# A change to a kernel

A Trainium2 kernel in raw Bass. Each change is traced through the code before it is run; then its result is given, and at the end why.

## The inputs

From the reference program:

~~~python
D_MODEL = 1024
BATCH = 1
SEQ = 512
DEPTH = 1
HEAD_DIM = 64
ROPE_THETA = 10000.0
RMS_EPS = 1e-6
NEG_INF = -1e30
Q_BLOCK = 64
A_HEADS = 8
IDX_HEADS = 8
IDX_DIM = 32
DSA_TOPK_MAX = 256
B_HEADS = 8
B_KV_HEADS = 2
B_GROUP = B_HEADS // B_KV_HEADS
CMP_LEN = 32
CMP_STRIDE = 16
CMP_HIDDEN = 128
SLC_LEN = 64
SLC_TOPN = 16
WINDOW = 512
N_GROUPS = 4
EXPERTS_PER_GROUP = 8
N_EXPERTS = N_GROUPS * EXPERTS_PER_GROUP
TOP_K_INNER = 2
D_EXPERT = 256
MOE_BLOCK = 256
IN_SPLITS = (A_HEADS * HEAD_DIM, HEAD_DIM, HEAD_DIM, IDX_HEADS * IDX_DIM, IDX_DIM, IDX_HEADS,
             B_HEADS * HEAD_DIM, 6 * B_KV_HEADS * HEAD_DIM, 3 * B_HEADS, D_MODEL, D_MODEL)
IN_WIDTH = sum(IN_SPLITS)
SPLIT_POINTS = tuple(int(v) for v in np.cumsum(IN_SPLITS)[:-1])
DEPTH_2 = 2
MIX_WIDTH = D_MODEL
ATT_WIDTH = MIX_WIDTH // 2
FOURIER_WIDTH = MIX_WIDTH - ATT_WIDTH
N_HEADS = 8
HEAD_DIM_2 = ATT_WIDTH // (2 * N_HEADS)
V_HEAD_DIM = 2 * HEAD_DIM_2
N_FGROUPS = 4
Q_BLOCK_2 = 128
def setup_inputs(seed=0):
    out = dict(first_inputs(seed))
    for name, value in second_inputs(seed + 1).items():
        if name != "x":
            out[name + "_2"] = value
    return out
def setup_inputs(seed=0):
    import zlib
    import numpy as np
    out = dict(_drawn_inputs(seed))
    spreads = {}
    factors = {'pe_k': 8.0,
     'b_group': 8.0,
     'b_expert': 8.0,
     'norm_final': 2.699,
     'ln_in_g_2': 5.126,
     'ln_in_b_2': 3.022,
     'subln_g_2': 38.45,
     'b_f_2': 34.529,
     'ln1_g_2': 3.953,
     'ln1_b_2': 3.587,
     'ln2_g_2': 3.871,
     'ln2_b_2': 10.131}
    for name, (base, spread) in spreads.items():
        noise = np.random.default_rng([zlib.crc32(name.encode()), seed]).standard_normal(out[name].shape)
        drawn = base * np.exp(spread * noise) if base else spread * noise
        out[name] = jnp.asarray(drawn.astype(out[name].dtype))
    for name, factor in factors.items():
        out[name] = (out[name] * factor).astype(out[name].dtype)
    return out
~~~

## The kernel

This version passes the check below. Parts that the changes do not touch are left out, as marked.

~~~python
from contextlib import ExitStack
import math
import numpy as np
import concourse.bass as bass
from concourse import mybir
F32 = mybir.dt.float32
F32R = mybir.dt.float32r
I32 = mybir.dt.int32
U32 = mybir.dt.uint32
ALU = mybir.AluOpType
ACT = mybir.ActivationFunctionType
AX = mybir.AxisListType.X
P = 128
S = 512
# ... lines 15 to 57 left out
class Chain:
    def __init__(self, e, sem, n=0):
        self.e, self.sem, self.n = e, sem, n
    def wait(self, back=0):
        if self.n > back:
            self.e.wait_ge(self.sem, self.n - back)
    def inc(self, inst):
        inst.then_inc(self.sem, 1)
        self.n += 1
# ... lines 67 to 71 left out
    chunks, at, twins = [], {}, {}
    def add(name, w, kt, ks, cols, cw, rows="(k p) n -> p k n"):
# ... lines 74 to 131 left out
    place, before, last, r = [], [], {}, 0
# ... lines 133 to 143 left out
def build_program(nc, io):
    with ExitStack() as ctx:
        sems = {}
        goes_on = {
# ... lines 148 to 163 left out
            "da_s": ("mg_v", 40), "da_hi": ("mg_x1", 8), "da_lo": ("n2_x", 8),
            "ff_s": ("tk", 99), "ff_u": ("rq_v", 0), "ff_h": ("cv", 10), "ff_l": ("ve0", 0),
# ... lines 166 to 174 left out
        def sem(name):
            name = goes_on.get(name, (name,))[0]
            if name not in sems:
                sems[name] = ctx.enter_context(nc.semaphore("s_" + name))
            return sems[name]
        def at(name, n=0):
            return sem(name), goes_on.get(name, (name, 0))[1] + n
# ... lines 182 to 379 left out
        FR = M.f(22, 512)
# ... lines 381 to 395 left out
        SA = M.f(11, 256)
# ... lines 397 to 490 left out
        def lo_to(e, n):
            while halved["lo"] < n:
# ... lines 493 to 497 left out
                e.tensor_tensor(flat(wlo[HX[i]], i), flat(raw[RX[i][0]], i), fr(flat(whi[HX[i]], i)), ALU.subtract).then_inc(sem("w_lo"), 1)
# ... lines 499 to 525 left out
        def gemm_tok(e, name, c0, xhi, xlo, kt, width, banks, free, after=None, tail=0, behind=None, head=0):
# ... lines 527 to 551 left out
        def gemm_feat(e, name, c0, xhi, xlo, kt, bs, free, after=None):
# ... lines 553 to 597 left out
        def turn_dve(e, u, t, hi, lo, banks):
            for g in range(2):
# ... lines 600 to 602 left out
                e.tensor_tensor(l, pv, fr(h), ALU.subtract).then_inc(sem("tr_lo"), 1)
# ... lines 604 to 628 left out
        def gained_lo(e, n, t, hi, lo):
            for g in ((0, 1) if t < 3 else (1, 0)):
# ... lines 631 to 637 left out
                e.tensor_tensor(l, EV[g].rearrange("p (k n) -> p k n", k=4), fr(h), ALU.subtract).then_inc(sem("tr_lo"), 1)
# ... lines 639 to 727 left out
        def gpsimd_constants(e):
            c = Chain(e, *at("const"))
# ... lines 730 to 816 left out
        def rope(e, c, x, nh, half, cs, sn, tm):
# ... lines 818 to 827 left out
            c.inc(e.tensor_tensor(x1, tmp[0], tmp[1], ALU.subtract))
# ... lines 829 to 874 left out
        def vector_index(e, i):
            if i == -1:
                proj_landed(e, 3)
                e.wait_ge(*at("rt", 22))
                c = Chain(e, *at("ix_rope"))
                rope(e, c, PJ[:, :, KI:KI + 32], 1, 16, CS[:, :, 0:32:2], SN[:, :, 0:32:2], TM)
                rope(e, c, PJ[:, :, QI:QI + 128], 4, 16, CS[:, :, 0:32:2], SN[:, :, 0:32:2], TM)
            if i == 1:
                rope(e, Chain(e, *at("ix_rope", 12)), PJ[:, :, QI + 128:QI + 256], 4, 16, CS[:, :, 0:32:2], SN[:, :, 0:32:2], TM)
# ... lines 884 to 900 left out
            if i == 13:
                e.wait_ge(*at("mc", 2))
                for qt in (1, 2, 3):
                    d = slice(qt * P, qt * P + P)
                    e.wait_ge(*at("ix_acc", 21 + qt))
                    e.tensor_tensor(AC[:, qt - 1, d], AC[:, qt - 1, d], Mc[:, 384:512], ALU.subtract).then_inc(sem("ix_acc"), 1)
# ... lines 907 to 1027 left out
        def gpsimd_block_masks(e):
# ... lines 1029 to 1033 left out
            c = Chain(e, *at("cm"))
# ... lines 1035 to 1041 left out
        def vector_block_scores(e):
            c = Chain(e, *at("cv"))
# ... lines 1044 to 1053 left out
            c.inc(e.tensor_tensor(SCf, SCf, cf(0).unsqueeze(2).broadcast_to([P, 32, 31]), ALU.subtract))
# ... lines 1055 to 1057 left out
        def vector_block_weights(e):
            c = Chain(e, *at("cv", 6))
# ... lines 1060 to 1159 left out
        def vector_proj(e):
            c = Chain(e, *at("rt"))
# ... lines 1162 to 1211 left out
        def gpsimd_proj(e):
# ... lines 1213 to 1224 left out
            c = Chain(e, *at("rp"))
# ... lines 1226 to 1365 left out
        def vector_attention(e):
            for p in range(2):
                att_turned(e, p)
            for i in range(NB + 6):
# ... lines 1370 to 1372 left out
                if pr is not None:
                    (oh, ol), r = att_o(pr)
                    e.wait_ge(*at("at_oh", pr + 1))
                    e.tensor_tensor(ol[:, r, :], bank[OBK][:, :], fr(oh[:, r, :]), ALU.subtract).then_inc(sem("at_ol"), 1)
# ... lines 1377 to 1466 left out
        def vector_merge(e):
            c0 = CH["branch"]
            for i in range(4):
# ... lines 1470 to 1473 left out
                for f in range(2):
                    k = 2 * i + f
                    c = Chain(e, *at("mg_v", 5 * k))
# ... lines 1477 to 1485 left out
                    c.inc(e.tensor_tensor(MTlo[:, k, :], MM[f][:, 0, :], fr(MThi[:, k, :]), ALU.subtract))
# ... lines 1487 to 1585 left out
        rv = Chain(None, *at("rv"))
# ... lines 1587 to 1598 left out
        def vector_route(e):
# ... lines 1600 to 1620 left out
            w = Chain(e, *at("wr_v"))
# ... lines 1622 to 1648 left out
            c.inc(e.tensor_tensor(dm, m2, m1, ALU.subtract))
            c.inc(e.tensor_tensor(r3(10, 4), gl, bc(gx, 4), ALU.subtract))
# ... lines 1651 to 1684 left out
        def vector_crowded(e):
# ... lines 1686 to 1702 left out
            c.inc(e.tensor_tensor(cex, cur, ovn, ALU.subtract))
# ... lines 1704 to 1771 left out
        def gpsimd_route(e):
            c = Chain(e, *at("rt_g"))
# ... lines 1774 to 2027 left out
        def vector_over(e, j):
            for g in range(2):
                h, l = [x[:, 4 * g:4 * g + 4, :] for x in XTO[j % 2]]
                e.wait_ge(*at("ov_th", 2 * j + g + 1))
                e.tensor_tensor(l, bank[4 + g][:, :].rearrange("p (k n) -> p k n", k=4), fr(h), ALU.subtract).then_inc(sem("ov_tl"), 1)
            for s in range(6):
                e.wait_ge(*at("ov_wh", 6 * j + s + 1))
                e.tensor_tensor(OWR[s % 2][1], OW[s % 2], fr(OWR[s % 2][0]), ALU.subtract).then_inc(sem("ov_wl"), 1)
                if s == 3:
# ... lines 2037 to 2039 left out
                    e.tensor_tensor(ATO[1], bank[6][:, 0:256].rearrange("p (k n) -> p k n", k=2), fr(ATO[0]), ALU.subtract).then_inc(sem("ov_al"), 1)
# ... lines 2041 to 2133 left out
        def gpsimd_second(e):
            c = Chain(e, *at("bo"))
# ... lines 2136 to 2267 left out
        def vector_job(e, l, j):
# ... lines 2269 to 2276 left out
            if kind == "Q":
                m = e.scalar_tensor_tensor(out=QT[1][:, n, :], in0=o[:, :], scalar=qsc[:, n:n + 1], in1=fr(QT[0][:, n, :]), op0=ALU.mult, op1=ALU.subtract)
            elif kind == "K":
                m = e.tensor_tensor(KT[1][:, n, :], o[:, :], fr(KT[0][:, n, :]), ALU.subtract)
            elif kind == "C":
                m = e.tensor_tensor(AB[1][:, n, :], o[:, :], fr(AB[0][:, n, :]), ALU.subtract)
            elif kind == "D":
                m = e.scalar_tensor_tensor(out=CTlo[:, 4 + n, :], in0=o[:, :], scalar=bfc[:, 4 + n:5 + n], in1=fr(CThi[:, 4 + n, :]), op0=ALU.add, op1=ALU.subtract)
# ... lines 2285 to 2440 left out
        def vector_normed(e, l, p):
            e.wait_ge(*at("n_h", 4 * l + p + 1))
            e.tensor_tensor(CTlo[:, p, :], OO[p % 2], fr(CThi[:, p, :]), ALU.subtract).then_inc(sem("n_l"), 1)
# ... lines 2444 to 2447 left out
        def vector_mixer(e, l):
            c0 = CH[f"mix{l}"]
            e.wait_ge(*at("lp", 16 * (l + 1)))
            c = Chain(e, *at("lam_v", 2 * l))
# ... lines 2452 to 2456 left out
            if l == 0:
                e.wait_ge(*at("bo", 12))
                t_ = Chain(e, *at("toe"))
# ... lines 2460 to 2462 left out
            for x in range(2):
                e.wait_ge(*at("qk0_h", 4 * l + x + 1))
                e.scalar_tensor_tensor(out=QT[1][:, x, :], in0=lb(l)[4 + x][:, :], scalar=qsc[:, x:x + 1], in1=fr(QT[0][:, x, :]),
                                       op0=ALU.mult, op1=ALU.subtract).then_inc(sem("qk0_l"), 1)
# ... lines 2467 to 2469 left out
            e.tensor_tensor(C1s[1], c1, fr(C1s[0]), ALU.subtract).then_inc(sem("spl"), 2)
            e.wait_ge(*at("spl_h", 2 * l + 2))
            e.tensor_tensor(wfR[1], wf, fr(wfR[0]), ALU.subtract).then_inc(sem("spl"), 2)
            e.wait_ge(*at("lam_x", l + 1))
            c.inc(e.tensor_tensor(lamb[:, 4:5], lamb[:, 3:4], lamb[:, 2:3], ALU.subtract))
            c.wait()
            e.tensor_scalar(lamb[:, 5:6], lamb[:, 4:5], -LAM[l], None, ALU.add).then_inc(sem("lam"), 1)
            for x in range(2, 4):
                e.wait_ge(*at("qk0_h", 4 * l + x + 1))
                e.tensor_tensor(KT[1][:, x - 2, :], lb(l)[4 + x][:, :], fr(KT[0][:, x - 2, :]), ALU.subtract).then_inc(sem("qk0_l"), 1)
            for cs in range(2):
                e.wait_ge(*at("w_h", 2 * l + cs + 1))
                e.tensor_tensor(WC[1][:, cs, :], lb(l)[4 + cs][:, :], fr(WC[0][:, cs, :]), ALU.subtract).then_inc(sem("w_l"), 1)
# ... lines 2483 to 2485 left out
            for s in range(NST + 3):
# ... lines 2487 to 2489 left out
                if 11 <= s < 15:
                    e.wait_ge(*at("uf_h", 4 * l + s - 10))
                    e.tensor_tensor(UF[1][:, s - 11, :], UU[:, s - 11, :], fr(UF[0][:, s - 11, :]), ALU.subtract).then_inc(sem("uf_l"), 1)
# ... lines 2493 to 2528 left out
        def gpsimd_mixer(e, l):
            c0 = CH[f"mix{l}"]
            for s in range(NST):
                if 1 <= s <= 12:
# ... lines 2533 to 2536 left out
                    e.tensor_tensor(flat(wlo[HX[i]], i), flat(raw[RX[i][0]], i), fr(flat(whi[HX[i]], i)), ALU.subtract).then_inc(sem("w_lo"), 1)
                if 9 <= s < 13:
                    g = s - 9
                    u = UU[:, g, :]
                    c = Chain(e, *at("fold", 4 * (4 * l + g)))
                    job_left(e, l, f"U{g}")
                    e.tensor_tensor(UC[1][:, g, :], u[:, 0:2], fr(UC[0][:, g, :]), ALU.subtract).then_inc(sem("uc_l"), 1)
# ... lines 2544 to 2630 left out
        def tensor_ffn(e, l):
            for i in range(11):
# ... lines 2633 to 2636 left out
                def free_up(e, f, i=i):
                    if i >= 2:
                        e.wait_ge(*at("ff_u", 22 * l + 2 * (i - 2) + f + 1))
# ... lines 2640 to 2647 left out
        def tensor_down(e, l):
# ... lines 2649 to 2657 left out
            for q in range(7):
                if q == 0:
                    e.wait_ge(*at("ff_u", 22 * l + 20))
                elif q in (2, 4):
                    e.wait_ge(*at("ff_u", 22 * l + 22))
                elif q in (3, 5, 6):
                    e.wait_ge(*at(f"res_dn{l}", {3: 4, 5: 10, 6: 2}[q]))
                for c in range(6):
                    if q == 0:
                        e.wait_ge(*at("ff_l", 22 * l + min(13 + 2 * c, 22)))
# ... lines 2668 to 2680 left out
                        e.wait_ge(*at("res_dn0", 16))
                        turn(1)
            w = [chunk(e, c0 + 36 + c) for c in (3, 4, 5)]
            for x in range(2):
                for c in (3, 4, 5):
                    hi, lo = w[c - 3]
                    for kk in range(chunks[c0 + 36 + c][1]):
                        m = one(6, 2 * c + kk, kk, x, hi, lo)
                    if x == 1:
                        m.then_inc(sem("w_used"), 1)
                if x == 0:
                    m.then_inc(sem(f"mm_dn{l}"), 1)
            if l == 0:
                e.wait_ge(*at("res_dn0", 12))
                feat_halves(e, "fh1", CH["mix1"], NHhi, NHlo, (0, 1), 4, lambda f: turn({1: 2, 2: 3}[f]) if f else None)
        def scalar_ffn(e, l):
            for i in range(11):
                o, c0 = 4 * ((i + l) % 2), CH[f"gu{l}"] + 4 * i
                hi_to(e, c0 + 1 + HL)
                for f in range(2):
                    n = 22 * l + 2 * i + f
                    if f == 1:
                        e.wait_ge(*at("w_used", c0 + 2))
                    elif i == 0:
                        e.wait_ge(*at(f"mm_fg{l}", 1))
                    else:
                        e.wait_ge(*at(f"mm_gate{l}", i))
                    if i >= 1:
                        e.wait_ge(*at("ff_u", n - 1))
                    e.activation(SL[f], bank[o + f][:, :], ACT.Silu).then_inc(sem("ff_s"), 1)
                hi_to(e, min(c0 + 3 + HL, len(chunks)))
                for f in range(2):
                    k = 2 * i + f
                    e.wait_ge(*at("ff_u", 22 * l + k + 1))
                    if k == 11:
                        e.wait_ge(*at("ws_out", 16 * 24 * (l + 1)))
                    e.activation(DA[k < 11][0][:, k % 11, :], FR[:, k, 0:256], ACT.Copy).then_inc(sem("ff_h"), 1)
            scalar_down(e, l)
            meet(e)
        def down_block(q):
            return (None, None, SA, FR[:, 0:11, 0:256], FR[:, 11:22, 0:256], FR[:, 0:11, 256:512], FR[:, 11:22, 256:512])[q]
        def scalar_down(e, l):
            c0 = CH[f"dn{l}"]
            for p in range(42):
                q, c = divmod(p, 6)
                hi_to(e, c0 + p + 1)
                if 1 <= q <= 5 and c >= 3:
                    k0, k1 = DOWN_PARTS[c - 3]
                    e.wait_ge(*at("da_s", 44 * l + 44))
                    e.wait_ge(*at("w_used", c0 + 6 * q))
                    e.activation(DA[(q + 1) % 2][0][:, k0:k1, :], down_block(q + 1)[:, k0:k1, :], ACT.Copy).then_inc(sem("da_hi"), 1)
                if (q, c) == (2, 2):
                    e.wait_ge(*at("da_lo", 15 * l + 3))
                    e.dma_start(gD, io["ln2_g_2"][l:l + 1, :].rearrange("a n -> (a n)").partition_broadcast(P)).then_inc(sem("gD"), 16)
                    e.dma_start(bD, io["ln2_b_2"][l:l + 1, :].rearrange("a n -> (a n)").partition_broadcast(P)).then_inc(sem("gD"), 16)
                elif (q, c) == (5, 5):
                    ln_apply(e, 2 + 2 * l, 0)
                elif (q, c) == (6, 0):
                    ln_apply(e, 2 + 2 * l, 1)
                elif l == 0 and (q, c) == (6, 3):
                    gained_act(e, 2, 0, NHhi, DOWN_TURN)
                elif l == 0 and (q, c) == (6, 5):
                    hi_to(e, CH["mix1"] + 1)
                    gained_act(e, 2, 1, NHhi, DOWN_TURN)
            ln_apply(e, 2 + 2 * l, 2)
            if l == 0:
                hi_to(e, CH["mix1"] + 2)
                gained_act(e, 2, 2, NHhi, DOWN_TURN)
            ln_apply(e, 2 + 2 * l, 3)
            if l == 0:
                gained_act(e, 2, 3, NHhi, DOWN_TURN)
                hi_to(e, CH["mix1"] + 4)
        def vector_ffn(e, l):
            for i in range(11):
                o, c0 = 4 * ((i + l) % 2), CH[f"gu{l}"] + 4 * i
                lo_to(e, c0 + 3 + HL)
                for f in range(2):
                    n = 22 * l + 2 * i + f
                    e.wait_ge(*(at(f"mm_up{l}", i + 1) if f == 0 else at("w_used", c0 + 4)))
                    e.wait_ge(*at("ff_s", n + 1))
# ... lines 2761 to 2766 stand in the diff
                    settle(e, 1 + 2 * l, i, gO, bO)
                if i < 5:
                    add_quads(e, l, i, (2, 3))
                if i == 4:
                    add_quads(e, l, 5, (0, 1, 2, 3))
            vector_down(e, l)
            meet(e)
        def down_sum(e, l, q, t, j, n, before, op):
            d, b = Hs[:, t, 512 * j:512 * j + 512], bank[swapped(l, DOWN_BANKS[q])[t % 2]][:, :]
            if before == 0:
                e.wait_ge(*at("ln_ov", 8 * l + 4 + t + 1))
                e.scalar_tensor_tensor(out=d, in0=d, scalar=ALPHA, in1=b, op0=ALU.mult, op1=op).then_inc(sem(f"res_dn{l}"), 1)
# ... lines 2779 to 2784 stand in the diff
        def down_stats(e, l, t, s, n, m):
            u = 2 + 2 * l
            down_half(e, l, t, s, n)
            e.wait_ge(*at("ln_c", 12 * u + m))
            e.bn_aggr(ln_mv[:, t, :], ln_bn[:, t, :, :].rearrange("p s w -> p (s w)")).then_inc(sem("ln_c"), 1)
            e.wait_ge(*at("ln_c", 12 * u + m + 1))
            e.tensor_scalar(ln_n[:, t:t + 1], ln_mv[:, t, 1:2], 1e-5, None, ALU.add).then_inc(sem("ln_st"), 1)
        def down_sums(e, l, q):
            e.wait_ge(*at("w_used", CH[f"dn{l}"] + 6 * q + 6))
            if q == 0:
                for t in (0, 1):
                    down_sum(e, l, q, t, 0, 1 + t, 0, ALU.add)
            elif q == 1:
                for t in (0, 1):
                    down_sum(e, l, q, t, 0, 3 + t, 1 + t, ALU.add)
                for t in (0, 1):
                    down_half(e, l, t, 0, 3 + t)
            elif q == 2:
                for t in range(NT):
                    down_sum(e, l, q, t, 1, 5 + t, 0, ALU.add)
            elif q == 3:
                for t in (0, 1):
                    down_sum(e, l, q, t, 1, 9 + t, 5 + t, ALU.subtract)
            elif q == 4:
                for t in (0, 1):
                    down_sum(e, l, q, t, 1, 11 + t, 9 + t, ALU.add)
                for t in (0, 1):
                    down_stats(e, l, t, 1, 11 + t, 3 + 2 * t)
            elif q == 5:
                for t in (2, 3):
                    down_sum(e, l, q, t, 1, 11 + t, 5 + t, ALU.subtract)
                for t in (2, 3):
                    down_sum(e, l, q, t, 0, 13 + t, 0, ALU.add)
                for t in (2, 3):
                    down_half(e, l, t, 1, 11 + t)
        def down_last(e, l, t):
            if t == 2:
                e.wait_ge(*at(f"mm_dn{l}", 1))
            else:
                e.wait_ge(*at("w_used", CH[f"dn{l}"] + 42))
            down_sum(e, l, 6, t, 0, 15 + t, 13 + t, ALU.add)
            down_stats(e, l, t, 0, 15 + t, 5 + 2 * t)
        def vector_down(e, l):
            c0, u = CH[f"dn{l}"], 2 + 2 * l
# ... lines 2829 to 2834 stand in the diff
                    e.wait_ge(*at("da_hi", 15 * l + 3 * (q - 1) + c - 2))
                    e.tensor_tensor(al[:, k0:k1, :], down_block(q + 1)[:, k0:k1, :], fr(ah[:, k0:k1, :]), ALU.subtract).then_inc(sem("da_lo"), 1)
                if c == 2 and q >= 1:
                    down_sums(e, l, q - 1)
                if (q, c) == (5, 4):
                    ln_shift(e, u, 0)
                    ln_shift(e, u, 1)
                elif (q, c) == (6, 4):
                    if l == 0:
                        gained_hi(e, 2, 0, NHhi)
                        gained_lo(e, 2, 0, NHhi, NHlo)
                    else:
                        e.wait_ge(*at("gD", 64))
                        for t in (0, 1):
                            ln_gain(e, 4, t, gD)
                            ln_offset_dve(e, 4, t, bD)
            if l == 0:
                lo_to(e, CH["mix1"] + 1)
                gained_hi(e, 2, 1, NHhi)
                gained_lo(e, 2, 1, NHhi, NHlo)
            down_last(e, l, 2)
            ln_shift(e, u, 2)
            if l == 0:
                lo_to(e, CH["mix1"] + 2)
            down_last(e, l, 3)
            ln_shift(e, u, 3)
            for t in (2, 3):
                if l == 0:
                    gained_dve(e, 2, t, DOWN_TURN)
                    gained_hi(e, 2, t, NHhi)
                    gained_lo(e, 2, t, NHhi, NHlo)
                else:
                    ln_gain(e, 4, t, gD)
                    ln_offset_dve(e, 4, t, bD)
            if l == 0:
                lo_to(e, CH["mix1"] + 4)
# ... lines 2871 to 2894 stand in the diff
            u = 2 + 2 * l
            ln_root(e, u, 0)
            ln_root(e, u, 1)
            for t in (0, 1):
                if l == 0:
                    gained_pool(e, 2, t, NHhi)
                else:
                    ln_offset_pool(e, 4, t, bD)
            ln_root(e, u, 2)
            ln_root(e, u, 3)
            if l == 0:
                gained_pool(e, 2, 2, NHhi)
            else:
                for t in (2, 3):
                    ln_offset_pool(e, 4, t, bD)
        def sync_out(e):
            ov = io["out"].rearrange("(t p) n -> p t n", p=P)
            for t in range(NT):
                e.wait_ge(*at("ln_og", t + 1))
                e.wait_ge(*at("ln_ov", 16 + t + 1))
                e.dma_start(ov[:, t, :], Hs[:, t, :]).then_inc(sem("out"), 16)
            e.wait_ge(*at("out", 16 * NT))
        def tensor_program(e):
            tensor_norm1(e)
            tensor_proj(e)
            tensor_attention(e)
            tensor_merge(e)
            tensor_route(e)
            tensor_experts(e)
            over(e, tensor_over)
            tensor_final(e)
            for l in range(2):
                tensor_mixer(e, l)
                tensor_wo(e, l)
                tensor_ffn(e, l)
        def scalar_program(e):
            scalar_norm1(e)
            scalar_proj(e)
            scalar_attention(e)
            scalar_merge(e)
            scalar_route(e)
            scalar_experts(e)
            over(e, scalar_over)
            scalar_final(e)
            for l in range(2):
                scalar_mixer(e, l)
                scalar_wo(e, l)
                scalar_ffn(e, l)
        def vector_program(e):
            vector_norm1(e)
            vector_proj(e)
            vector_attention(e)
            vector_merge(e)
            vector_route(e)
            vector_experts(e)
            over(e, vector_over)
            vector_final(e)
            for l in range(2):
                vector_mixer(e, l)
                vector_wo(e, l)
                vector_ffn(e, l)
        def gpsimd_program(e):
            gpsimd_constants(e)
            gpsimd_norm1(e)
            gpsimd_proj(e)
            gpsimd_attention(e)
            gpsimd_route(e)
            gpsimd_experts(e)
            over(e, gpsimd_over)
            gpsimd_final(e)
            gpsimd_second(e)
            for l in range(2):
                gpsimd_mixer(e, l)
                gpsimd_wo(e, l)
                gpsimd_ffn(e, l)
        def sync_program(e):
            sync_norm1(e)
            load_chunks(e, 0, CH["mix0"])
            sync_gains(e)
            load_chunks(e, CH["mix0"], CH["mix0"] + RAW)
# ... lines 2975 to 3025 left out
~~~

## The check

Each version is built for the chip and then run in the instruction-level simulator with its race detector on. The run must end, and the outputs must be finite and agree with the reference within bounds. A version can fail by a data race, a semaphore race, a deadlock, NaN or inf, wrong values, a read of memory that it has not written, or a refusal by the build. The simulator fills memory that was never written with NaN and refuses most reads of bytes that still belong to an earlier tile.

## Change 1, to the kernel above

~~~diff
--- before.py
+++ after.py
@@ -2761,6 +2761,8 @@
                     e.tensor_tensor(FR[:, 2 * i + f, :], bank[o + 2 + f][:, :], SL[f], ALU.mult).then_inc(sem("ff_u"), 1)
                     if f == 0 and i < 5:
                         add_quads(e, l, i, (0, 1))
+                    if 2 * i + f >= 11:
+                        hidden_sums(e, l, 2 * i + f)
                 if i < 4:
                     if i == 0:
                         e.wait_ge(*at("gO", 32 * (l + 1)))
@@ -2779,6 +2781,22 @@
             else:
                 e.wait_ge(*at(f"res_dn{l}", before))
                 e.tensor_tensor(d, d, b, op).then_inc(sem(f"res_dn{l}"), 1)
+        def hidden_sums(e, l, k):
+            j, n = k - 11, 44 * l + 4 * (k - 11)
+            a11, a21, a12, a22 = FR[:, j, 0:256], FR[:, j, 256:512], FR[:, k, 0:256], FR[:, k, 256:512]
+            e.wait_ge(*at("ff_u", 22 * l + k + 1))
+            e.tensor_tensor(SA[:, j, :], a21, a22, ALU.subtract).then_inc(sem("da_s"), 1)
+            if j > 0:
+                last_hidden_sum(e, l, k - 1)
+            e.wait_ge(*at("da_s", n + (1 if j == 0 else 2)))
+            e.tensor_tensor(a21, a11, a21, ALU.subtract).then_inc(sem("da_s"), 1)
+            e.wait_ge(*at("da_s", n + (2 if j == 0 else 3)))
+            e.tensor_tensor(a11, SA[:, j, :], a11, ALU.subtract).then_inc(sem("da_s"), 1)
+        def last_hidden_sum(e, l, k):
+            j = k - 11
+            e.wait_ge(*at("ff_l", 22 * l + k + 1))
+            e.wait_ge(*at("da_s", 44 * l + 4 * j + (4 if k < 21 else 3)))
+            e.tensor_tensor(FR[:, k, 0:256], FR[:, k, 0:256], FR[:, j, 0:256], ALU.add).then_inc(sem("da_s"), 1)
         def down_half(e, l, t, s, n):
             e.wait_ge(*at(f"res_dn{l}", n))
             ln_half(e, t, s)
@@ -2829,6 +2847,8 @@
             for p in range(42):
                 q, c = divmod(p, 6)
                 lo_to(e, c0 + p + 1)
+                if p == 2:
+                    last_hidden_sum(e, l, 21)
                 if 1 <= q <= 5 and c >= 3:
                     k0, k1 = DOWN_PARTS[c - 3]
                     ah, al = DA[(q + 1) % 2]
@@ -2871,24 +2891,11 @@
         def gpsimd_ffn(e, l):
             for k in range(22):
                 j = k % 11
-                if k >= 11:
-                    c = Chain(e, *at("da_s", 44 * l + 4 * j))
-                    a11, a21, a12, a22 = FR[:, j, 0:256], FR[:, j, 256:512], FR[:, k, 0:256], FR[:, k, 256:512]
-                    e.wait_ge(*at("ff_u", 22 * l + k + 1))
-                    c.inc(e.tensor_tensor(SA[:, j, :], a21, a22, ALU.subtract))
-                    c.wait()
-                    c.inc(e.tensor_tensor(a21, a11, a21, ALU.subtract))
-                    c.wait()
-                    c.inc(e.tensor_tensor(a11, SA[:, j, :], a11, ALU.subtract))
                 e.wait_ge(*at("ff_h", 22 * l + k + 1))
                 if k == 11:
                     e.wait_ge(*at("ln_ov", 8 * l + 8))
                 ah, al = DA[k < 11]
                 e.tensor_tensor(al[:, j, :], FR[:, k, 0:256], fr(ah[:, j, :]), ALU.subtract).then_inc(sem("ff_l"), 1)
-                if k >= 11:
-                    e.wait_ge(*at("ff_l", 22 * l + k + 1))
-                    c.wait()
-                    c.inc(e.tensor_tensor(a12, a12, a11, ALU.add))
             gpsimd_down(e, l)
             meet(e)
         def gpsimd_down(e, l):
~~~

### Trace

1. The hunks in order.
   - Hunk 1: `vector_ffn` gains `hidden_sums(e, l, 2 * i + f)` for products 11 to 21.
   - Hunk 2: new `hidden_sums` and `last_hidden_sum`, which touch `SA`, `FR`, `da_s`, `ff_u` and `ff_l`.
   - Hunk 3: `vector_down` calls `last_hidden_sum(e, l, 21)` at p == 2.
   - Hunk 4: `gpsimd_ffn` loses all four sums per j, with their `ff_u`, `ff_l` and Chain waits. The lo split that increments `ff_l` stays.

2. Baseline of the counter. `"da_s": ("mg_v", 40)` puts `da_s` 40 above the merge's count. The merge uses `at("mg_v", 5 * k)` for k = 0..7, so it ends at 40. The numbers below are relative to that. In the old code, j = 0 reached 1, 2, 3 and 4, j = 1 started at 4, and the layer ended at 44. Old waits were exact: `Chain(e, *at("da_s", 44 * l + 4 * j))` followed by `c.wait()`. The scalar side waits for `44 * l + 44`.

3. Call points. Product 11 is i = 5, f = 1, since 2*5+1 = 11. Product 12 is i = 6, f = 0. The last is i = 10, f = 1, k = 21. `last_hidden_sum` runs from inside `hidden_sums` for k-1 = 11..20, and at p == 2 for 21. Each j therefore still gets four increments, 44 per layer, but the fourth is deferred past the next j's first.

4. First trip, l = 0, k = 11, j = 0, n = 0. `e.wait_ge(*at("ff_u", 22 * l + k + 1))` waits for 12, and the multiply just issued on Vector supplies it. The SA subtract takes `da_s` to 1. `j > 0` is false. The wait is n + 1 = 1 and is met; a21 gives 2. The wait n + 2 = 2 is met; a11 gives 3. The trip ends at 3, not 4, because a12 has not been added.

5. Are the overwritten rows of j = 0 finished with by their readers? a11 is `FR[:, 0, 0:256]`. Scalar copied it for `ff_h` 1, and much later issued the `ff_s` activation for product 11 on its strict FIFO queue; Vector waits for `ff_s` 12 before the product. GpSimd reads it too, in `e.tensor_tensor(al[:, j, :], FR[:, k, 0:256], ...)` with `ff_l` 1. In the old code GpSimd itself wrote a11 later, with each core on its own partitions. Now Vector writes it, and no printed wait on `ff_l` comes before the j = 0 write. For j ≥ 1 the inner `last_hidden_sum` waits for `ff_l` 22l + k, which covers GpSimd's earlier reads. For j = 0 the order rests on elapsed time, unless one of the omitted lines of `tensor_ffn`, `add_quads` or `settle` orders it. This stays open as a possible race. In time the GpSimd read comes about eleven products earlier.

6. Second trip, k = 12, j = 1, n = 4*(12-11) = 4. The `ff_u` wait for 13 is met by the multiply just issued. The SA subtract takes `da_s` from 3 to 4. Then `last_hidden_sum(e, l, 11)` waits for `ff_l` 12. GpSimd reaches that from `ff_h` 12, issued by Scalar after i = 5, with `ff_u` 12 already given and `ws_out` independent of Vector's sums as far as printed. It next waits for `da_s` 4*0 + 4 = 4, which is met. The add takes `da_s` to 5.

7. The next line is `e.wait_ge(*at("da_s", n + (1 if j == 0 else 2)))`, that is 4 + 2 = 6. The issued increments are three from j = 0, one SA and one deferred add: 5. Does any other instruction supply a sixth? GpSimd's four were removed. The next Vector increment is on a21, which stands behind this very wait in the same stream. Scalar only reads the count in printed code, and Tensor does not touch it. An omitted line adding to `mg_v` in this phase would have broken the old exact count of step 2, so the old code's agreement at 44 rules that out. The wait for 6 is never met.

8. Recheck of the arithmetic, as the constants look deliberate. Before j ≥ 1 the count is 4j - 1, because one add is deferred. After SA it is 4j = n, after the deferred add n + 1, and after a21 n + 2. The code asks n + 2 and n + 3, each one too many. The waits in `last_hidden_sum` do fit: 4j + 4 for k < 21 is the count after the next SA, and 43 is the count for k = 21. Only the two waits in `hidden_sums` are off, and they are off for every j from 1 to 10.

9. What stops. Vector stands at k = 12 and never issues the product for 13. GpSimd waits for `ff_h` 14 and Scalar for `ff_u` 14. The waiting is circular, with Vector waiting on its own later instruction.

10. Remaining places. Operands are fp32 in SBUF of width 256 on Vector, which is legal. The a12 add waits for `ff_l` k + 1, hence after GpSimd's read and, through `ff_h`, Scalar's. Tensor's q = 0 uses DA, not FR. The p == 2 call precedes the c ≥ 3 splits that wait for `da_hi`, which needs `da_s` 44, so its placement would be sound. The SA subtract reads a21 before a21 is overwritten, behind a wait.

11. Weighing. The unmet wait at k = 12 in layer 0 is certain on every schedule: it asks for 6 where 5 can arrive. The unordered GpSimd read of `FR[:, 0, 0:256]` against Vector's j = 0 write comes earlier in the program, but it is far apart in time and may be ordered by omitted lines, so it ranks second. The forecast is a hang on Vector in the first layer's hidden sums, with a reported data race as the lesser possibility.

Verdict before the run: it deadlocks (chance of passing: 3 in 100).

### Result

The version failed with a data race.

~~~text
RaceCondition: Single-core race (core 0)
WRITE(m209_258) without proper synchronization with prior op READ(m209_258) which is Pool instruction #346, but this WRITE is only synchronized with Pool instructions through #345.
Prior Instruction I-2741 :  PL TensorTensor wait:S[s_cv]>=11 out=[dt.float32r@m211_260_set:[[2816, 128], [1, 256]]] in=[dt.float32@m209_258_set:[[11264, 128], [1, 256]], dt.float32@m210_259_set:[[2816, 128], [1, 256]]] op=AluOpType.subtract  update:S[s_ve0]++1
Current Instruction I-21163 : DVE TensorTensor wait:S[s_mg_v]>=42 out=[dt.float32@m209_258_set:[[11264, 128], [1, 256]]] in=[dt.float32@m226_275_set:[[2816, 128], [1, 256]], dt.float32@m209_258_set:[[11264, 128], [1, 256]]] op=AluOpType.subtract  update:S[s_mg_v]++1
~~~

## Trying a fix

Step 5 found it: Pool I-2741, waiting `s_cv`>=11 (`ff_h` 1) and raising `s_ve0` (`ff_l`), reads the rows that DVE I-21163 overwrites after `s_mg_v`>=42. An `ff_l` wait for j = 0 is needed. Step 7's unreachable waits, hidden behind it, need lowering too.

~~~diff
--- before.py
+++ after.py
@@ -2789,7 +2789,9 @@
             if j > 0:
                 last_hidden_sum(e, l, k - 1)
-            e.wait_ge(*at("da_s", n + (1 if j == 0 else 2)))
+            else:
+                e.wait_ge(*at("ff_l", 22 * l + 1))
+            e.wait_ge(*at("da_s", n + 1))
             e.tensor_tensor(a21, a11, a21, ALU.subtract).then_inc(sem("da_s"), 1)
-            e.wait_ge(*at("da_s", n + (2 if j == 0 else 3)))
+            e.wait_ge(*at("da_s", n + 2))
             e.tensor_tensor(a11, SA[:, j, :], a11, ALU.subtract).then_inc(sem("da_s"), 1)
         def last_hidden_sum(e, l, k):
~~~

For j = 0 the `ff_l` wait puts Pool's first split before the write of `a11`; later j have the wait in `last_hidden_sum`. The `da_s` waits n + 1 and n + 2 are now reachable for every j, each layer ends at 44, and Pool needs nothing from the sums. The remaining risk is an unprinted reader of the bytes under `SA[:, 1:, :]` that only Pool used to wait for; it seems small. Chance of passing: 85 in 100.

The patched version passed the check.

The run confirms both parts together: the added `ff_l` wait and the lowered `da_s` waits; neither was tested alone, and the patched version was not run on a chip. The patch cures the race and keeps the deferred fourth sum. For j ≥ 1 the wait for n + 1 also puts the a21 subtract behind the deferred add, which it does not read. Pool waits for no count of the sums, but it is not free of them: its split k waits through `ff_h` for product k, which stands behind the sums of k - 1 in Vector's stream. No cycle closes, because those sums wait for no split later than k - 2. The printed lines show no other place to mend.

## Why change 1 failed

Two engines that touch the same bytes, at least one of them writing, need a chain of waits between them; the Trainium skill's architecture page calls unsynced concurrent access to the same memory a real hazard. Before the change Pool's own `c.wait()`, ahead of its write of `a11`, kept the read ahead of the write. The second rule: a wait for a count that only a later instruction of the same stream can supply never ends. A lagging Pool could read the changed a11 on a chip; how often is not run. By the printed increments the failing version's wait for 6 would also hang a chip; no run shows that.

The trace in hindsight. Step 5 left the pair open: "For j = 0 the order rests on elapsed time". Step 11 then ranked it second because it is "far apart in time and may be ordered by omitted lines". The checker asks for a chain of waits; distance in time supplies none, and the message shows that no omitted line does. The race is also met first in program order, at k = 11, while the hang needs k = 12.

The hang of steps 6 to 8 holds on recount, but the first run never reached it.

Step 6 omitted Pool's wait `e.wait_ge(*at("ln_ov", 8 * l + 8))` at k == 11, one more condition before `ff_l` 12. It does not change the count.

To carry over. When a write moves from one engine to another, look for a chain of waits to each other read or write of those bytes that the old engine's own order or its waits had covered, and check the first trip separately where a guard such as `j > 0` skips that wait. Rank such a gap by where the program meets it, and do not discount it because the read lies far back in time.
